# A change to a kernel

A Trainium2 kernel in raw Bass. Each change is traced through the code before it is run; then its result is given, and at the end why.

## The inputs

From the reference program:

~~~python
D_MODEL = 1024
BATCH = 1
SEQ = 256
DEPTH = 2
DEC_BATCH = 8
DEC_SEQ = 16
PAST_LEN = 128
CHUNK = 64
N_META = 16
MIX_WIDTH = D_MODEL
ATTN_WIDTH = MIX_WIDTH // 2
POOL_WIDTH = MIX_WIDTH - ATTN_WIDTH
HEAD_DIM = 64
N_HEADS = ATTN_WIDTH // (2 * HEAD_DIM)
POOL_WINDOWS = (2, 4, 8, 16)
N_POOL_GROUPS = len(POOL_WINDOWS)
POOL_GROUP_WIDTH = POOL_WIDTH // N_POOL_GROUPS
POOL_STATE = max(POOL_WINDOWS) - 1
IN_COLS = 3 * ATTN_WIDTH + POOL_WIDTH
N_EXPERTS = 16
N_EXPERT_GROUPS = 4
EXPERTS_PER_GROUP = N_EXPERTS // N_EXPERT_GROUPS
TOP_K = 2
D_EXPERT = D_MODEL // 2
Q_BLOCK = 128
ALPHA = (2 * DEPTH) ** 0.25
BETA = (8 * DEPTH) ** -0.25
LN_EPS = 1e-5
kernel_name = 'hybrid_stream_diffattn_pool_grouped_moe'
_drawn_inputs = setup_inputs
def setup_inputs(seed: int = 0) -> dict:
    key = jax.random.key(seed)
    ks = jax.random.split(key, 24)
    f32 = jnp.float32
    def nrm(k, shape, scale):
        return jax.random.normal(k, shape, f32) * scale
    v_col_scale = jnp.ones((IN_COLS,), f32).at[2 * ATTN_WIDTH:3 * ATTN_WIDTH].set(BETA)
    return {
        'x_prompt': nrm(ks[0], (BATCH, SEQ, D_MODEL), 1.0),
        'x_sample': nrm(ks[1], (DEC_BATCH, DEC_SEQ, D_MODEL), 1.0),
        'cache_k': nrm(ks[2], (DEPTH, DEC_BATCH, PAST_LEN, N_HEADS, 2 * HEAD_DIM), 1.0),
        'cache_v': nrm(ks[3], (DEPTH, DEC_BATCH, PAST_LEN, N_HEADS, 2 * HEAD_DIM), BETA),
        'state_pool': nrm(ks[4], (DEPTH, DEC_BATCH, POOL_STATE, POOL_WIDTH), 1.0),
        'meta_tokens': nrm(ks[5], (N_META, D_MODEL), 1.0),
        'ln_in_g': 1.0 + nrm(ks[6], (D_MODEL,), 0.05),
        'ln_in_b': nrm(ks[7], (D_MODEL,), 0.02),
        'w_in': nrm(ks[8], (DEPTH, D_MODEL, IN_COLS), D_MODEL ** -0.5) * v_col_scale,
        'lambda_qk': nrm(ks[9], (DEPTH, 4, HEAD_DIM), 0.1),
        'subln_w': 1.0 + nrm(ks[10], (DEPTH, 2 * HEAD_DIM), 0.05),
        'w_pool': nrm(ks[11], (DEPTH, N_POOL_GROUPS, POOL_GROUP_WIDTH, POOL_GROUP_WIDTH), POOL_GROUP_WIDTH ** -0.5),
        'pool_scale': 1.0 + nrm(ks[12], (DEPTH, POOL_WIDTH), 0.1),
        'w_out': nrm(ks[13], (DEPTH, MIX_WIDTH, D_MODEL), MIX_WIDTH ** -0.5 * BETA),
        'ln1_g': 1.0 + nrm(ks[14], (DEPTH, D_MODEL), 0.05),
        'ln1_b': nrm(ks[15], (DEPTH, D_MODEL), 0.02),
        'router_w': nrm(ks[16], (D_MODEL, N_EXPERTS), D_MODEL ** -0.5),
        'router_b': nrm(ks[17], (N_EXPERTS,), 0.01),
        'w_gate': nrm(ks[18], (DEPTH, N_EXPERTS, D_MODEL, D_EXPERT), D_MODEL ** -0.5),
        'w_up': nrm(ks[19], (DEPTH, N_EXPERTS, D_MODEL, D_EXPERT), D_MODEL ** -0.5),
        'w_down': nrm(ks[20], (DEPTH, N_EXPERTS, D_EXPERT, D_MODEL), D_EXPERT ** -0.5 * BETA),
        'ln2_g': 1.0 + nrm(ks[21], (DEPTH, D_MODEL), 0.05),
        'ln2_b': nrm(ks[22], (DEPTH, D_MODEL), 0.02),
    }
def setup_inputs(seed=0):
    import zlib
    import numpy as np
    out = dict(_drawn_inputs(seed))
    spreads = {}
    factors = {}
    for name, (base, spread) in spreads.items():
        noise = np.random.default_rng([zlib.crc32(name.encode()), seed]).standard_normal(out[name].shape)
        drawn = base * np.exp(spread * noise) if base else spread * noise
        out[name] = __import__('jax').numpy.asarray(drawn.astype(out[name].dtype))
    for name, factor in factors.items():
        out[name] = (out[name] * factor).astype(out[name].dtype)
    return out
~~~

## The kernel

This version passes the check below. Parts that the changes do not touch are left out, as marked.

~~~python
from contextlib import ExitStack
import numpy as np
import concourse.bass as bass
from concourse import mybir
F32 = mybir.dt.float32
F32R = mybir.dt.float32r
I32 = mybir.dt.int32
U32 = mybir.dt.uint32
ALU = mybir.AluOpType
ACT = mybir.ActivationFunctionType
X = mybir.AxisListType.X
DEPTH, D, NMETA, SEQ, DB, DS, PAST = 2, 1024, 16, 256, 8, 16, 128
P = 128
KT = D // P
HEADS, HD = 4, 64
AW = HEADS * 2 * HD
NTOK = NMETA + SEQ + DB * DS
TC = [16, 144, 272, 0]
TN = [128, 128, 128, 16]
DEC = TC[2]
NE, NG, EPG = 16, 4, 4
# ... lines 22 to 30 left out
NEG = -1e30
# ... lines 32 to 37 left out
C_ID, C_LN, C_HALF, C_EARLY = 0, 128, 128 + 16 * NORMS, 130 + 16 * NORMS
C_TRI = C_EARLY
C_ONE, C_D1, C_D0, C_DD, C_DM = C_TRI + 128, C_TRI + 256, C_TRI + 528, C_TRI + 672, C_TRI + 928
C_IOTA = C_TRI + 1056
C_PG, C_ROW, C_POOL = (C_IOTA + n for n in (128, 132, 148))
C_SUB, C_SCALE, C_RW, C_RB, C_END = (C_POOL + n for n in (64, 66, 74, 202, 218))
# ... lines 44 to 65 left out
    for col, first, n in ((C_D1, 128, 272), (C_D0, 0, 144)):
# ... lines 67 to 86 left out
def tiles_of(l):
    return range(4) if l + 1 < DEPTH else range(3)
# ... lines 89 to 126 left out
def program(nc, t, o):
    ctx = ExitStack()
    with ctx:
        start = {}
        def sb(name, shape, dt=F32):
            out = ctx.enter_context(nc.sbuf_tensor(name, shape, dt))
            start[name] = nc.sbuf_base - 4 * int(np.prod(shape[1:]))
            return out
# ... lines 135 to 138 left out
        PS = ctx.enter_context(nc.psum_tensor("PS", [P, 8, 512], F32))
        ring = sb("ring", [P, SLOTS, CH])
        H = sb("H", [P, 4, D])
        FT = sb("FT", [P, KT, NTOK])
        QK = sb("QK", [P, 2 * HEADS * NTOK])
        CT = sb("CT", [P, C_END - 0])
        M = sb("M", [P, 7216])
        N = sb("N", [P, 4885])
# ... lines 147 to 151 left out
        stats = sb("stats", [P, 4, 16])
# ... lines 153 to 155 left out
        ident, tri, ones = (CT[:, c:c + P] for c in (C_ID, C_TRI, C_ONE))
# ... lines 157 to 180 left out
        hot = [N[:, 1300 + 512 * k:1812 + 512 * k].rearrange("p (t s) -> p t s", t=4) for k in range(2)]
        vals = N[:, 2324:2708].rearrange("p (t k n) -> p t k n", t=4, k=2)
        place = N[:, 2708:2716].rearrange("p (t k) -> p t k", t=4)
        mask = N[:, 2716:2780].rearrange("p (t e) -> p t e", t=4)
        oh = N[:, 272:400].rearrange("p (t k e) -> p t k e", t=4, k=2)
        ex = [N[:, 172 + 16 * i:188 + 16 * i] for i in range(4)]
        wide_p = N[:, 236:268].rearrange("p (k e) -> p k e", k=2)
        pick_p, psum_p = N[:, 268:270], N[:, 270:271]
        sel, t0, wide2 = N[:, 32:48], N[:, 48:64], N[:, 64:96].rearrange("p (k e) -> p k e", k=2)
        pairs6 = N[:, 96:120].rearrange("p (g n) -> p g n", g=NG)
        score, tied, pen = N[:, 120:124], N[:, 124:128], N[:, 128:132]
        top8, e12 = N[:, 132:140], N[:, 140:142]
        negmax, esum = N[:, 142:146], N[:, 146:150]
# ... lines 194 to 201 stand in the diff
        rw = CT[:, C_RW:C_RW + KT * NE].rearrange("p (k e) -> p k e", k=KT)
        rb_ = CT[:, C_RB:C_RB + NE]
        xg = [M[:, 1024 * i:1024 * i + 1024] for i in range(2)]
        x_hi = [rounded(f"x_hi{i}", "M", 2048 + 1024 * i, 1024) for i in range(2)]
        x_lo = [rounded("x_lo0", "N", 3840, 1024), rounded("x_lo1", "DD", 0, 1024)]
        w_hi = [rounded(f"w_hi{i}", buf, at, SUB) for i, (buf, at) in
                enumerate((("QK", 0), ("N", 2816), ("QK", SUB), ("QK", 2 * SUB)))]
# ... lines 209 to 211 left out
        FTlo = rounded("FTlo", "FT", 0, KT * NTOK)[:, :].rearrange("p (k n) -> p k n", k=KT)
        wo_hi = [rounded(f"wo_hi{i}", "ring", s * CH, CH)[:, :].rearrange("p (k n) -> p k n", k=KT)
                 for i, s in enumerate((1, 4))]
# ... lines 215 to 261 left out
        xo_hi, xo_lo, wo_hi_done, wo_lo_done = sem("xo_hi"), sem("xo_lo"), sem("wo_hi_done"), sem("wo_lo_done")
# ... lines 263 to 265 left out
        op_ps, res_done = sem("op_ps"), sem("res_done")
        xs_out = sem("xs_out")
        lg_ps, lg_max, ex_done, mask_done, rank_ps, rank_read = (
            sem("lg_ps"), sem("lg_max"), sem("ex_done"), sem("mask_done"), sem("rank_ps"), sem("rank_read"))
        hot_done, idx_in, idx_ps, idx_ready, routed = (
            sem("hot_done"), sem("idx_in"), sem("idx_ps"), sem("idx_ready"), sem("routed"))
# ... lines 272 to 290 left out
        seat0_done, shared = sem("seat0_done"), sem("shared")
# ... lines 292 to 333 left out
        def xo_rows(k, j):
            c = slice(TC[j], TC[j] + TN[j])
            lo = OTlo[:, k, c] if k < HEADS else D4lo[:, k - HEADS, c]
            return (XOq if k < 2 and TN[j] == P else XOhi)[:, k, c], lo
        def out_bank(n):
            return (0, 2, 0, 6)[n]
# ... lines 340 to 352 stand in the diff
        DVE_TURNS = 4
        def sum_count(l, n):
            return sum(len(order(LN2[m])) for m in range(l)) + n + 1
# ... lines 356 to 361 left out
        def turn_rows(n, half, rows):
# ... lines 363 to 370 left out
        def _(sp):
# ... lines 372 to 427 left out
            for l in range(DEPTH):
# ... lines 429 to 431 left out
                for s in (1, 3, 2) if l > 0 else range(4):
                    load_in(l, s, more if l > 0 else 0, rb)
                    if l == 0 and s == 0:
# ... lines 435 to 439 left out
                        sp.dma_start(CT[:, C_EARLY:C_END], t["table"][:, C_EARLY:C_END]).then_inc(consts_in, 16)
                for half, s in enumerate(OUT_SLOT):
                    sp.wait_ge(proj_ps, 16 * l + 1 + max(POS[4 * s + c] for c in range(4)))
                    load(s, t["w_out"][l, :, 512 * half:512 * half + 512].rearrange("(k p) n -> p k n", p=P))
                    if l == 0:
                        if half == 0:
                            sp.wait_ge(zeros_set, 1)
                        sp.dma_start(ys[half][0:768, :].rearrange("(a p) n -> p a n", p=64),
                                     zeros.unsqueeze(1).broadcast_to([64, 12, D])).then_inc(ys_zero, 16)
# ... lines 449 to 470 left out
        def _(pe):
# ... lines 472 to 485 left out
            def turn_sum(l, n):
                q = LN1[l]
                j = order(q)[n]
                pe.wait_ge(res_done, 4 * l + n + 1)
                pe.wait_ge(hx_dve, TURNED[q] + n)
                pe.wait_ge(hx_act, TURNED[q] + n)
                for ks in (range(DVE_TURNS), range(DVE_TURNS, KT)):
                    for k in ks:
                        bank, at = turned_at(q, n, k)
                        mm = pe.transpose(PS[:, bank, at:at + TN[j]], H[0:TN[j], j, k * P:(k + 1) * P],
                                          ident[0:TN[j], 0:TN[j]])
                    mm.then_inc(hx_ps, 1)
# ... lines 498 to 505 left out
                                      H[0:TN[j], j, k * P:(k + 1) * P], ident[0:TN[j], 0:TN[j]])
                mm.then_inc(h_turned, 1)
            def logits(l, n):
# ... lines 509 to 518 stand in the diff
                tiles = order(LN1[l])
# ... lines 520 to 534 stand in the diff
                j = tiles[n]
                if wide:
                    pe.wait_ge(shared, 4 * l + n + 1)
                c = slice(0, (3 if wide else 2) * NE)
                for k in range(2):
                    mm = pe.matmul(PS[:, bank, c], hot[k][0:TN[j], j, :], vals[0:TN[j], j, k, c],
                                   start=(n == 0 and k == 0), stop=(n == len(tiles) - 1 and k == 1),
                                   skip_group_check=True)
# ... lines 543 to 554 stand in the diff
                    e, n = emptied(l, i - 2)
                    pe.wait_ge(task_act if e == "act" else task_dve, n)
                return 4 + i % 2
# ... lines 558 to 714 left out
            def out_part(l, n, ks, halves=(0, 1), first=False, last=False):
                j = order(LN1[l])[n]
                for k in ks:
                    hi, lo = xo_rows(k, j)
                    for half in halves:
                        out = PS[0:TN[j], out_bank(n) + half, :]
                        w, low = (a[:, k % 2, :] for a in wo(half, k // 2)[1:])
                        pe.matmul(out, hi, w, start=(first and k == ks[0]), stop=False)
                        pe.matmul(out, hi, low, start=False, stop=False)
                        mm = pe.matmul(out, lo, w, start=False, stop=(last and k == ks[-1]))
                if last:
                    mm.then_inc(op_ps, 1)
            def out_early(l, j):
                if j == 11:
                    pe.wait_ge(proj_sb, 16 * (l + 1))
                    pe.wait_ge(xo_lo, xo_count(l, "heads01"))
                    pe.wait_ge(wo_lo_done, wo_count(l, 1, 0))
                    out_part(l, 0, (0, 1), first=True)
                if j == 12:
                    pe.wait_ge(wo_lo_done, wo_count(l, 1, 3))
                    for g in range(3):
                        pe.wait_ge(xo_lo, xo_count(l, f"pool{g}"))
                        out_part(l, 0, (4 + g,))
                if j == 13:
                    pe.wait_ge(score_max, BASE[l] + len(UNITS[l]))
                    out_part(l, 1, (0, 1), halves=(0,), first=True)
                    pe.wait_ge(xo_lo, xo_count(l, "pool3"))
                    out_part(l, 0, (7,))
                if j == 14:
                    pe.wait_ge(xo_lo, xo_count(l, "head2"))
                    pe.wait_ge(wo_lo_done, wo_count(l, 1, 1))
                    out_part(l, 0, (2,))
            def attention(l, rb):
# ... lines 748 to 770 left out
                pe.wait_ge(xo_lo, xo_count(l, "frames0"))
# ... lines 772 to 774 left out
            def out_proj(l):
                tiles = order(LN1[l])
                out_part(l, 1, (0, 1), halves=(1,), first=True)
                out_part(l, 1, (4, 5))
                pe.wait_ge(o_scaled, BASE[l] + 12)
                o_turned(l, 11)
                turn_sum(l, 0)
                out_part(l, 1, (6, 7))
                if l == 0:
                    o_turned(l, 12)
# ... lines 785 to 790 stand in the diff
                    out_part(l, n, (4, 5, 6), first=True)
                    turn_sum(l, n - 1)
                    rank(l, n - 2)
                    out_part(l, n, (7,))
                    logits(l, n - 1)
                    out_part(l, n, (0, 1))
                    out_part(l, n, (2, 3), last=True)
            def first_x(l, n):
                tiles = order(LN1[l])
                j = tiles[n]
                pe.wait_ge(h_done, ln_count(LN1[l], n))
# ... lines 802 to 809 left out
            def keys_turned(l, heads):
                pe.wait_ge(res_done, 4 * l + len(order(LN1[l])) - 1)
                for h in heads:
                    if h >= 1:
                        pe.wait_ge(k_kept, HEADS * l + h)
                    bank = key_bank(l)
                    for x in range(4):
                        mm = pe.transpose(PS[0:TN[x], bank, x * P:(x + 1) * P], kT[:, h, TC[x]:TC[x] + TN[x]], ident)
                    mm.then_inc(k_turned, 1)
            def route(l):
# ... lines 820 to 835 stand in the diff
                keys_turned(l, (3,))
# ... lines 837 to 844 stand in the diff
                    gathered = PAIRS * (rb + r) + i + 1
                    pe.wait_ge(xg_in[par], 16 * (gathered - l - 1 if par == 0 else gathered))
                    if not (isinstance(i, int) and i == 0 and par == 0):
# ... lines 848 to 1011 left out
            for l in range(DEPTH):
# ... lines 1013 to 1019 left out
                with pe.If(more > 0):
                    pe.wait_ge(sum_kept[l], len(tiles_of(l)))
                    with pe.Fori(1, R) as r:
# ... lines 1023 to 1025 left out
                        mm.then_inc(idx_ps, 1)
# ... lines 1027 to 1032 left out
        def _(dve):
            steps = [0]
            def did(ins):
                steps[0] += 1
                ins.then_inc(dve_step, 1)
                return steps[0]
            def after(n):
                dve.wait_ge(dve_step, n)
            def then(ins):
                after(did(ins))
            def ln_front(q, j):
# ... lines 1044 to 1049 left out
                dve.tensor_scalar(st[:, 14:15], st[:, 13:14], EPS, None, ALU.add).then_inc(ln_var, 1)
            def ln_z(n):
                j = order(0)[n]
                rows = TN[j]
# ... lines 1054 to 1065 left out
            def ln_h_shift(q, n, src, gained_at):
                j = order(q)[n]
                after(gained_at)
                dve.scalar_tensor_tensor(H[0:TN[j], j, :], src, stats[0:TN[j], j, 15:16], gb[0:TN[j], 1, :], ALU.mult,
                                         ALU.add).then_inc(h_done, 1)
# ... lines 1071 to 1088 left out
            def router_gained(l):
                q = LN1[l]
                for out, c in ((rwg, C_LN + 16 * q), (rwb, C_LN + 16 * q + KT)):
                    last = did(dve.tensor_tensor(out[:, :, :], rw, CT[:, c:c + KT].unsqueeze(2).broadcast_to([P, KT, NE]),
                                                 ALU.mult))
                after(last)
                for k, x in enumerate((rwg, rwb)):
                    last = did(dve.tensor_reduce(rw_sum[:, k, :], x[:, :, :].rearrange("p k e -> p e k"), X, ALU.add))
                after(last)
                dve.sem_inc(rw_gained, 1)
            def offsets(l, n):
                j = order(LN1[l])[n]
                p = slice(0, TN[j])
# ... lines 1102 to 1108 stand in the diff
                c = slice(TC[j], TC[j] + TN[j])
                dve.wait_ge(ft_hi, n + 1)
                dve.tensor_tensor(FTlo[:, :, c], FT[:, :, c], FThi[:, :, c].bitcast(F32), ALU.subtract
                                  ).then_inc(ft_lo[0], 1)
            def w_split(l, n):
                w, lo = w_chunk(CHUNK_ORDER[n])
                dve.wait_ge(wp_hi_done, 16 * l + n + 1)
                dve.tensor_tensor(lo, w, wp(n).bitcast(F32), ALU.subtract).then_inc(wp_lo_done, 1)
            def wo_split(l, half, quarter):
                w, hi, lo = wo(half, quarter)
                dve.wait_ge(wo_hi_done, wo_count(l, half, quarter))
                dve.tensor_tensor(lo, w, hi.bitcast(F32), ALU.subtract).then_inc(wo_lo_done, 1)
            def front(l, i):
# ... lines 1122 to 1127 left out
                if kind == "meta":
# ... lines 1129 to 1133 left out
                    dve.tensor_tensor(xm, xm, mx.unsqueeze(2).broadcast_to([NMETA, 8, NMETA]),
                                      ALU.subtract).then_inc(score_max, 1)
# ... lines 1136 to 1188 left out
            def o_scale(l, i):
                dve.wait_ge(rs_done, BASE[l] + i + 1)
                if UNITS[l][i][0] == "meta":
# ... lines 1192 to 1195 left out
                    after(c)
# ... lines 1197 to 1203 left out
            def qz_filled(l, h):
                dve.wait_ge(proj_sb, 16 * l + POS[chunk_of(Q_, h)] + 1)
                q = qT[:, h, DEC:NTOK].rearrange("p (c o t) -> p c o t", o=2, t=DS)
# ... lines 1207 to 1213 stand in the diff
                dve.wait_ge(lg_ps, 4 * l + n + 1)
                after(offset_at)
# ... lines 1216 to 1223 stand in the diff
                s4 = sel[p].rearrange("p (g e) -> p g e", g=NG)
                c = did(dve.tensor_tensor(pairs6[p, :, 0:3], s4[:, :, 0:3], s4[:, :, 1:4], ALU.add))
                c = did(dve.tensor_tensor(pairs6[p, :, 3:5], s4[:, :, 0:2], s4[:, :, 2:4], ALU.add))
                c = did(dve.tensor_tensor(pairs6[p, :, 5:6], s4[:, :, 0:1], s4[:, :, 3:4], ALU.add))
                after(c)
                then(dve.tensor_reduce(score[p], pairs6[p], X, ALU.max))
                then(dve.tensor_reduce(best[p, 0:1], score[p], X, ALU.max))
                then(dve.scalar_tensor_tensor(tied[p], score[p], best[p, 0:1], CT[p, C_PG:C_PG + NG], ALU.is_ge,
                                              ALU.mult))
                then(dve.tensor_reduce(first[p, 0:1], tied[p], X, ALU.max))
                then(dve.tensor_scalar(pen[p], tied[p], first[p, 0:1], NEG, ALU.not_equal, ALU.mult))
                then(dve.tensor_tensor(t0[p].rearrange("p (g e) -> p g e", g=NG), s4,
                                       pen[p].unsqueeze(2).broadcast_to([TN[j], NG, EPG]), ALU.add))
                then(dve.max(top8[p], t0[p]))
                then(dve.max_index(where8[p], top8[p], t0[p]))
                then(dve.tensor_copy(e12[p], where8[p, 0:2]))
                then(dve.tensor_tensor(oh[p, j], CT[p, C_IOTA:C_IOTA + NE].unsqueeze(1).broadcast_to([TN[j], 2, NE]),
                                       e12[p].unsqueeze(2).broadcast_to([TN[j], 2, NE]), ALU.is_equal))
                dve.tensor_tensor(mask[p, j, :], oh[p, j, 0, :], oh[p, j, 1, :], ALU.add).then_inc(mask_done, 1)
                rows = CT[p, C_ROW + 4 * j:C_ROW + 4 * j + 4].rearrange("p (k h) -> p k h", k=2)
                for h in range(2):
                    then(dve.tensor_tensor(vals[p, j, :, NE * h:NE * h + NE], oh[p, j],
                                           rows[:, :, h:h + 1].broadcast_to([TN[j], 2, NE]), ALU.mult))
            def made_hot(l, n, placed_at):
                j = order(LN1[l])[n]
                p = slice(0, TN[j])
                after(placed_at)
                for k in range(2):
                    last = dve.tensor_scalar(hot[k][p, j, :], CT[p, C_IOTA:C_IOTA + P], place[p, j, k:k + 1], None,
                                             ALU.is_equal)
                last.then_inc(hot_done, 1)
# ... lines 1255 to 1264 stand in the diff
                dve.sem_inc(rank_read, 1)
                placed_at = did(dve.tensor_reduce(place[p, j, :], wide2[p], X, ALU.add))
                if n + 1 == len(order(LN1[l])):
                    made_hot(l, n, placed_at)
                    then(dve.tensor_tensor(counts[p], rank, mask[p, j, :], ALU.add))
                return placed_at
            def index(rb, r, bank):
                dve.wait_ge(idx_ps, rb + r + 1)
                dve.tensor_scalar(idx[:, :, :], PS[:, bank, 0:2 * NE].rearrange("p (k e) -> p k e", k=2), FAR, None,
                                  ALU.add).then_inc(idx_ready, 1)
                return dve.tensor_copy(seat_gate, PS[:, bank, 2 * NE:3 * NE])
            def last_share(l, partial):
                dve.wait_ge(share_ps, l + 1)
                after(partial)
                dve.tensor_tensor(seat_gate, seat_gate, PS[:, 5, 0:NE], ALU.add).then_inc(share_in, 1)
# ... lines 1280 to 1300 left out
            def moe_round(l, rb, r, seated):
# ... lines 1302 to 1315 left out
                def split_up(i, par, n, js):
                    E = 16 * (rb + r) + 2 * i + par
                    for j in js:
                        w, lo = quarter(3 * par + n, j)
                        dve.wait_ge(up_hi, 8 * E + 4 * n + j + 1)
                        dve.tensor_tensor(lo, w, w_hi[j][:, :].bitcast(F32), ALU.subtract).then_inc(up_lo, 1)
# ... lines 1322 to 1344 left out
                def first_rest():
                    dve.wait_ge(end_hi, 3 * l + 1)
                    dve.scalar_tensor_tensor(ob_lo[0][:, :].rearrange("p (b n) -> p b n", b=2), PS[:, 5:7, :],
                                             seat_gate[:, NE - 2:NE - 1],
                                             ob_hi[0][:, :].bitcast(F32).rearrange("p (b n) -> p b n", b=2),
                                             ALU.mult, ALU.subtract).then_inc(o_sb, 1)
                def last_rest(half):
                    c = slice(512 * half, 512 * half + 512)
                    dve.wait_ge(end_hi, 3 * l + 2 + half)
                    dve.scalar_tensor_tensor(ob_lo[1][:, c], PS[:, half, :], seat_gate[:, NE - 1:NE],
                                             ob_hi[1][:, c].bitcast(F32), ALU.mult, ALU.subtract).then_inc(end_lo, 1)
# ... lines 1356 to 1358 left out
                def end_places():
                    groups = [(slice(0, P), slice(0, 3))] + ([(slice(0, NMETA), slice(3, 4))] if l == 0 else [])
                    for p, T in groups:
                        shape = [p.stop, T.stop - T.start, 2, 2]
# ... lines 1363 to 1466 left out
            def shifted(l, n, c):
# ... lines 1468 to 1471 left out
                dve.scalar_tensor_tensor(H[p, j, :], gained_rows[n % 2][p], stats[p, j, 15:16], gb_two[p, 1, :],
                                         ALU.mult, ALU.add).then_inc(h_done, 1)
# ... lines 1474 to 1482 left out
            def other_rounds(l, rb, R):
# ... lines 1484 to 1488 left out
                dve.wait_ge(sum_kept[l], len(tiles_of(l)))
# ... lines 1490 to 1492 left out
                dve.wait_ge(rest_in[l], 32 * len(tiles_of(l)))
                dve.memset(PS[:, :, :], 0.0).then_inc(sum_kept[l], 1)
                dve.wait_ge(sum_kept[l], len(tiles_of(l)) + 1)
# ... lines 1496 to 1562 left out
            for l in range(DEPTH):
# ... lines 1564 to 1567 left out
                for j in range(16):
# ... lines 1569 to 1581 left out
                    if 1 <= j <= units:
                        back(l, j - 1)
                    if j == 4:
# ... lines 1585 to 1590 stand in the diff
                    b = out_bank(n)
                    st = stats[0:rows, j, :]
                    last = n + 1 == len(tiles)
                    c = did(dve.scalar_tensor_tensor(H[0:rows, j, :], H[0:rows, j, :], ALPHA,
                                                     PS[0:rows, b:b + 2, :].rearrange("p k n -> p (k n)"), ALU.mult,
                                                     ALU.add, accum_out=st[:, 13:14] if last else None))
                    after(c)
# ... lines 1598 to 1604 stand in the diff
                    if n == 0 and l == 0:
                        o_scale(l, 12)
                    if n > 0 and n + 1 < len(tiles):
                        gained_at = ln_h_gain(q, n, gained1[n % 2][0:rows])
                        turned_sum(q, n)
                    else:
                        turned_sum(q, n)
                        gained_at = ln_h_gain(q, n, gained1[n % 2][0:rows])
                    dve.wait_ge(ln_rstd, ln_count(q, n))
# ... lines 1614 to 1622 stand in the diff
                done = steps[0]
                if l + 1 < DEPTH:
                    with dve.If(more > 0):
                        other_rounds(l, rb, R)
                    closing(l)
                else:
                    with dve.If(more < 1):
                        closing(l)
                    steps[0] = done
# ... lines 1632 to 1636 left out
        def _(act):
# ... lines 1638 to 1640 left out
            def load_ck(l, h):
# ... lines 1642 to 1645 left out
                act.dma_start(M[:, 0:1024], t["cache_k"][l, h]).then_inc(ck_in, 16)
            def load_cv(l, h):
                if h > 0:
                    act.wait_ge(cv_used, HEADS * l + h)
                act.dma_start(M[:, 1024:2048], t["cache_v"][l, h]).then_inc(cv_in, 16)
# ... lines 1651 to 1666 left out
            def ft_split(q, n):
# ... lines 1668 to 1671 left out
                act.activation(FThi[:, :, c], FT[:, :, c], ACT.Copy).then_inc(ft_hi, 1)
# ... lines 1673 to 1680 left out
            def squared_rows(l, n):
# ... lines 1682 to 1686 left out
                act.activation(square_rows[p], H[p, j, :], ACT.Square, bias=stats[p, j, 13:14], accum_out=stats[p, j, 14:15]).then_inc(ln_var, 1)
            def squared_last(l, j):
                p = slice(0, TN[j])
                act.wait_ge(last_mean, l + 1)
                act.activation(square_rows[p], H[p, j, :], ACT.Square, scale=-1.0, bias=stats[p, j, 12:13],
                               accum_out=stats[p, j, 14:15]).then_inc(ln_var, 1)
# ... lines 1693 to 1757 left out
            def pooled(l, g):
# ... lines 1759 to 1762 left out
                act.activation(D4[:, g, :], PS[:, bank, 0:NTOK], ACT.Copy,
                               scale=CT[:, C_SCALE + 4 * l + g:C_SCALE + 4 * l + g + 1]).then_inc(task_act, 1)
            def exps(l, i):
# ... lines 1766 to 1768 left out
                if kind == "meta":
                    xm = x[0:NMETA].rearrange("p m n -> p (m n)")[:, 0:128]
                    act.activation(xm, xm, ACT.Exp, scale=SCALE).then_inc(exp_done, 1)
# ... lines 1772 to 1774 left out
                for m in range(2):
                    last = act.activation(x[:, m, 0:n], x[:, m, 0:n], ACT.Exp, bias=sm[:, 2 + m:3 + m], scale=SCALE,
                                          accum_out=sm[:, 4 + m:5 + m])
                last.then_inc(exp_done, 1)
            def squared(l, i):
# ... lines 1780 to 1784 left out
                else:
# ... lines 1786 to 1788 left out
                    last = act.activation(squares, PS[:, 6 + i % 2, 0:P], ACT.Square, scale=P ** -0.5,
                                          accum_out=ssq[:, i:i + 1])
# ... lines 1791 to 1958 left out
            act.dma_start(CT[:, 0:C_EARLY], t["table"][:, 0:C_EARLY]).then_inc(early_in, 16)
# ... lines 1960 to 1973 left out
            for l in range(DEPTH):
# ... lines 1975 to 1978 left out
                for m in CHUNKS_AT[-1]:
# ... lines 1980 to 1982 left out
                    if l == 0 and POS[m] == 0:
                        act.wait_ge(lam_sum, DEPTH)
                        act.activation(lam[:, 2:6], lam[:, 2:6], ACT.Exp).then_inc(lam_exp, 1)
# ... lines 1986 to 2030 left out
                load_gb(LN1[l], t["ln1_g"][l], t["ln1_b"][l])
                mixed(l, 11)
                xo_split(l, "decode", ("o", 11))
                last = len(order(LN1[l])) - 1
                for n, j in enumerate(order(LN1[l])):
                    if n == last:
                        squared_last(l, j)
                    turned_sum(LN1[l], n)
                    if n == last:
                        k_rows(l, (0, 1))
# ... lines 2041 to 2050 stand in the diff
                more = act.value_load(more_rounds[0:1, 0:1], min_val=0, max_val=3)
                R = more + 1
                with act.If(more < 1):
# ... lines 2054 to 2064 left out
        def _(pool):
            steps = [0]
            def then(ins):
                steps[0] += 1
                ins.then_inc(pool_step, 1)
                pool.wait_ge(pool_step, steps[0])
# ... lines 2071 to 2090 left out
            def results_added(l):
                pool.wait_ge(h_scaled, l + 1)
                for k in range(2):
                    for j in order(LN2[l]):
                        if k == 1:
                            pool.wait_ge(y_in[j], 32 * l + 16)
                        pool.dma_start(H[0:TN[j], j, :], result_rows(l, k, j), accum_op=ALU.add).then_inc(y_in[j], 16)
            def rest_added(l):
                for k in range(2):
                    for j in tiles_of(l):
                        pool.dma_start(H[0:TN[j], j, :], result_rows(l, k, j), accum_op=ALU.add).then_inc(rest_in[l], 16)
                    pool.wait_ge(rest_in[l], 16 * (k + 1) * len(tiles_of(l)))
# ... lines 2103 to 2120 left out
            def pooling_means(l, g):
# ... lines 2122 to 2129 left out
                pool.tensor_tensor(D4[:, g, DEC:NTOK].rearrange("p (b n) -> p b n", b=DB),
                                   win[:, EXT:EW].rearrange("p (b n) -> p b n", b=DB)[:, :, STATE:STATE + DS],
                                   dec[:, :, STATE:STATE + DS], ALU.subtract).then_inc(d4_done, 1)
            def xo_rest(l, what):
                x, hi, lo = xo(what)
                pool.wait_ge(xo_hi, xo_count(l, what))
                pool.tensor_tensor(lo, x, hi.bitcast(F32), ALU.subtract).then_inc(xo_lo, 1)
# ... lines 2137 to 2147 left out
            def share(l, n):
                j = order(LN1[l])[n]
                p = slice(0, TN[j])
                pool.wait_ge(mask_done, 4 * l + n + 1)
                then(pool.tensor_tensor(wide_p[p], oh[p, j], ex[n][p].unsqueeze(1).broadcast_to([TN[j], 2, NE]),
                                        ALU.mult))
                for m in (8, 4, 2):
                    then(pool.tensor_tensor(wide_p[p, :, 0:m], wide_p[p, :, 0:m], wide_p[p, :, m:2 * m],
                                            ALU.add))
                then(pool.tensor_tensor(pick_p[p], wide_p[p, :, 0], wide_p[p, :, 1], ALU.add))
                then(pool.tensor_tensor(psum_p[p], pick_p[p, 0:1], pick_p[p, 1:2], ALU.add))
                then(pool.tensor_tensor(psum_p[p], psum_p[p], half[p, 0:1], ALU.pow))
                then(pool.tensor_tensor(psum_p[p], psum_p[p], psum_p[p], ALU.mult))
                then(pool.tensor_tensor(gates[p, j, :], pick_p[p], psum_p[p].broadcast_to([TN[j], 2]), ALU.mult))
                pool.tensor_tensor(vals[p, j, :, 2 * NE:3 * NE], oh[p, j], gates[p, j, :].unsqueeze(2).broadcast_to([TN[j], 2, NE]),
                                   ALU.mult).then_inc(shared, 1)
            def rows_out(l, n):
                j = order(LN1[l])[n]
                pool.wait_ge(h_done, ln_count(LN1[l], n))
                pool.dma_start(xs[P * j:P * j + TN[j], :], H[0:TN[j], j, :]).then_inc(xs_out, 16)
# ... lines 2168 to 2208 left out
            for l in range(DEPTH):
# ... lines 2210 to 2236 left out
                tiles = order(LN1[l])
                for n in range(len(tiles)):
                    ln_power(LN1[l], n)
                    if n == 0:
                        if l == 0:
# ... lines 2242 to 2252 stand in the diff
                moe_round(l, rb, 0, True)
                pool.wait_ge(routed, l + 1)
                more = pool.value_load(more_rounds[0:1, 0:1], min_val=0, max_val=3)
                R = more + 1
                done = steps[0]
                with pool.If(more < 1):
                    for n in range(len(tiles_of(l))):
                        row_power(l, n)
                steps[0] = done
                with pool.Else():
                    for j in tiles_of(l):
                        pool.wait_ge(y_in[j], 32 * (l + 1))
                    pool.dma_start(ys[l][0:768, :].rearrange("(a p) n -> p a n", p=64),
                                   zeros.unsqueeze(1).broadcast_to([64, 12, D])).then_inc(ys_again[l], 16)
# ... lines 2267 to 2306 left out
    for name, shape in _OUTS:
# ... lines 2308 to 2311 left out
~~~

## The check

Each version is built for the chip and then run in the instruction-level simulator with its race detector on. The run must end, and the outputs must be finite and agree with the reference within bounds. A version can fail by a data race, a semaphore race, a deadlock, NaN or inf, wrong values, a read of memory that it has not written, or a refusal by the build. The simulator fills memory that was never written with NaN and refuses most reads of bytes that still belong to an earlier tile.

## Change 1, to the kernel above

~~~diff
--- before.py
+++ after.py
@@ -194,8 +194,17 @@
         rcp, best, first, pick, psum, total = (N[:, 150 + 2 * i:152 + 2 * i] for i in range(6))
         many = N[:, 162:166]
         counts = N[:, 0:16]
+        TWO = slice(1, 4, 2)
+        lgt2, sel2, t2, offset2 = (M[:, c:c + 32].rearrange("p (t e) -> p t e", t=2) for c in (3648, 3680, 3712, 3744))
+        pairs2 = M[:, 3776:3824].rearrange("p (g n) -> p g n", g=2 * NG)
+        score2, tied2, pen2 = (M[:, c:c + 8].rearrange("p (t g) -> p t g", t=2) for c in (3824, 3832, 3840))
+        top2 = M[:, 3848:3864].rearrange("p (t n) -> p t n", t=2)
+        rcp2, best2, first2 = M[:, 3864:3866], M[:, 3866:3868], M[:, 3868:3870]
+        e12_2 = M[:, 3870:3874].rearrange("p (t k) -> p t k", t=2)
+        ex2 = N[:, 188:220].rearrange("p (t e) -> p t e", t=2)
         seat0 = N[:, 788:1300].rearrange("p (t s) -> p t s", t=4)
         where8 = sb("where8", [P, 8], U32)
+        where2 = sb("where2", [P, 2, 8], U32)
         rwg, rwb = sb("rwg", [P, KT, NE]), sb("rwb", [P, KT, NE])
         rw_sum, rw_all = sb("rw_sum", [P, 2, NE]), sb("rw_all", [P, 2, NE])
         offset, lgt, mean_rstd = sb("offset", [P, NE]), sb("lgt", [P, NE]), sb("mean_rstd", [P, 4])
@@ -340,13 +349,19 @@
         def xo_count(l, what):
             return len(XO) * l + list(XO).index(what) + 1
         def order(q):
-            return (0, 1, 3, 2) if q == 0 else tuple(tiles_of((q - 1) // 2))
+            return (0, 1, 3, 2) if q <= 1 else tuple(tiles_of((q - 1) // 2))
         def ln_count(q, n):
             return sum(len(order(p)) for p in range(q)) + n + 1
         def key_bank(l):
             return 6 * (len(order(LN1[l])) % 2)
         def rank_bank(l, n):
             return 4 if n + 1 == len(order(LN1[l])) else 5
+        def two(l, n):
+            return l == 0 and n in (1, 2)
+        def logit_at(l, n):
+            return NE if l == 0 and n == 2 else 0
+        def rank_at(l, n):
+            return 64 + logit_at(l, n)
         LN1 = [1, 3]
         LN2 = [2, 4]
         TURNED = [0, 4, 8, 8]
@@ -509,10 +524,11 @@
                 j, q = order(LN1[l])[n], LN1[l]
                 pe.wait_ge(hx_dve, TURNED[q] + n + 1)
                 pe.wait_ge(hx_act, TURNED[q] + n + 1)
-                if n >= 1:
+                if n >= 1 and logit_at(l, n) == 0:
                     pe.wait_ge(ex_done, 4 * l + n)
+                c = logit_at(l, n)
                 for k in range(KT):
-                    mm = pe.matmul(PS[0:TN[j], 4, 0:NE], FT[:, k, TC[j]:TC[j] + TN[j]], rwg[:, k, :], start=(k == 0),
+                    mm = pe.matmul(PS[0:TN[j], 4, c:c + NE], FT[:, k, TC[j]:TC[j] + TN[j]], rwg[:, k, :], start=(k == 0),
                                    stop=(k == KT - 1))
                 mm.then_inc(lg_ps, 1)
             def rank(l, n):
@@ -520,15 +536,16 @@
                 j = tiles[n]
                 bank = rank_bank(l, n)
                 pe.wait_ge(ex_done, 4 * l + n + 1)
-                if n >= 1:
+                c = slice(rank_at(l, n), rank_at(l, n) + NE)
+                if n >= 1 and logit_at(l, n) == 0:
                     pe.wait_ge(rank_read, 4 * l + n)
                 pe.wait_ge(mask_done, 4 * l + n)
                 for m in range(n):
                     i = tiles[m]
-                    pe.matmul(PS[0:TN[j], bank, 64:64 + NE], ones[0:TN[i], 0:TN[j]], mask[0:TN[i], i, :], start=(m == 0),
+                    pe.matmul(PS[0:TN[j], bank, c], ones[0:TN[i], 0:TN[j]], mask[0:TN[i], i, :], start=(m == 0),
                               stop=False)
                 pe.wait_ge(mask_done, 4 * l + n + 1)
-                pe.matmul(PS[0:TN[j], bank, 64:64 + NE], tri[0:TN[j], 0:TN[j]], mask[0:TN[j], j, :], start=(n == 0),
+                pe.matmul(PS[0:TN[j], bank, c], tri[0:TN[j], 0:TN[j]], mask[0:TN[j], j, :], start=(n == 0),
                           stop=True).then_inc(rank_ps, 1)
             def index_part(l, n, bank, wide):
                 tiles = order(LN1[l])
@@ -543,12 +560,12 @@
                 return mm
             def last_share(l):
                 last = len(order(LN1[l])) - 1
-                for n in (last - 1, last):
+                for n in range(1, last + 1):
                     j = order(LN1[l])[n]
                     pe.wait_ge(shared, 4 * l + n + 1)
                     for k in range(2):
                         mm = pe.matmul(PS[:, 5, 0:NE], hot[k][0:TN[j], j, :], vals[0:TN[j], j, k, 2 * NE:3 * NE],
-                                       start=(n < last and k == 0), stop=(n == last and k == 1))
+                                       start=(n == 1 and k == 0), stop=(n == last and k == 1))
                 mm.then_inc(share_ps, 1)
             def task_bank(l, i):
                 if i >= 2:
@@ -785,6 +802,21 @@
                 logits(l, 0)
                 pe.wait_ge(xo_lo, xo_count(l, "frames1"))
                 out_part(l, 1, (2, 3), last=True)
+                if l == 0:
+                    pe.wait_ge(res_done, 4 * l + 1)
+                    pe.wait_ge(xo_lo, xo_count(l, "meta"))
+                    out_part(l, 2, (4, 5, 6), first=True)
+                    turn_sum(l, 1)
+                    rank(l, 0)
+                    out_part(l, 2, (7,))
+                    logits(l, 1)
+                    out_part(l, 2, (0, 1, 2, 3), last=True)
+                    out_part(l, 3, (4, 5, 6), first=True)
+                    turn_sum(l, 2)
+                    out_part(l, 3, (7, 0))
+                    logits(l, 2)
+                    out_part(l, 3, (1, 2, 3), last=True)
+                    return
                 for n in range(2, len(tiles)):
                     pe.wait_ge(res_done, 4 * l + n - 1)
                     pe.wait_ge(xo_lo, xo_count(l, "decode" if n == 2 else "meta"))
@@ -820,16 +852,16 @@
                 last = len(order(LN1[l])) - 1
                 pe.wait_ge(hx_dve, TURNED[LN1[l]] + last)
                 pe.wait_ge(hx_act, TURNED[LN1[l]] + last)
-                rank(l, last - 1)
+                for n in range(1, last):
+                    rank(l, n)
                 first_x(l, 0)
                 turn_sum(l, last)
                 for n in range(1, last - 1):
                     first_x(l, n)
                 keys_turned(l, (0,))
                 logits(l, last)
-                pe.wait_ge(hot_done, 4 * l + last - 1)
-                for n in range(last - 1):
-                    index_part(l, n, key_bank(l) + 1, True)
+                pe.wait_ge(hot_done, 4 * l + 1)
+                index_part(l, 0, key_bank(l) + 1, True)
                 keys_turned(l, (1,))
                 keys_turned(l, (2,))
                 first_x(l, last - 1)
@@ -837,8 +869,9 @@
                 rank(l, last)
                 first_x(l, last).then_inc(xt_ps, 1)
                 pe.wait_ge(hot_done, 4 * l + last + 1)
-                index_part(l, last - 1, key_bank(l) + 1, False)
-                index_part(l, last, key_bank(l) + 1, False).then_inc(idx_ps, 1)
+                for n in range(1, last + 1):
+                    mm = index_part(l, n, key_bank(l) + 1, False)
+                mm.then_inc(idx_ps, 1)
             def moe_round(l, rb, r, seated):
                 def turn_x(i, par):
                     E = 16 * (rb + r) + 2 * i + par
@@ -1102,7 +1135,8 @@
                 if n == 0:
                     dve.wait_ge(rw_in, l + 1)
                 then(dve.tensor_tensor(mean_rstd[p, j:j + 1], stats[p, j, 12:13], stats[p, j, 15:16], ALU.mult))
-                return did(dve.scalar_tensor_tensor(offset[p], rw_all[p, 0, :], mean_rstd[p, j:j + 1], rw_all[p, 1, :],
+                out = offset2[p, n - 1] if two(l, n) else offset[p]
+                return did(dve.scalar_tensor_tensor(out, rw_all[p, 0, :], mean_rstd[p, j:j + 1], rw_all[p, 1, :],
                                                     ALU.mult, ALU.subtract))
             def ft_rest(q, n):
                 j = order(q)[n]
@@ -1207,7 +1241,57 @@
                 for odd in range(2):
                     last = dve.tensor_copy(qz[:, h, :, odd, DS * odd:DS * odd + DS], q[:, :, odd, :])
                 last.then_inc(qz_done, 1)
-            def choose(l, n, offset_at, placed_at):
+            def choose_two(l, offset_at, placed_at):
+                n, tiles = 1, (order(LN1[l])[1], order(LN1[l])[2])
+                dve.wait_ge(lg_ps, 4 * l + 3)
+                after(offset_at)
+                for m, j in enumerate(tiles):
+                    p = slice(0, TN[j])
+                    c = did(dve.scalar_tensor_tensor(lgt2[p, m], PS[p, 4, NE * m:NE * m + NE], stats[p, j, 15:16],
+                                                     offset2[p, m], ALU.mult, ALU.subtract))
+                after(c)
+                dve.tensor_reduce(negmax[:, TWO], lgt2, X, ALU.max, negate=True).then_inc(lg_max, 2)
+                made_hot(l, 0, placed_at)
+                dve.wait_ge(ex_done, 4 * l + 3)
+                then(dve.reciprocal(rcp2, esum[:, TWO]))
+                for m in range(2):
+                    c = did(dve.scalar_tensor_tensor(sel2[:, m], ex2[:, m], rcp2[:, m:m + 1], rb_, ALU.mult, ALU.add))
+                after(c)
+                s8 = sel2.rearrange("p t (g e) -> p (t g) e", g=NG)
+                c = did(dve.tensor_tensor(pairs2[:, :, 0:3], s8[:, :, 0:3], s8[:, :, 1:4], ALU.add))
+                c = did(dve.tensor_tensor(pairs2[:, :, 3:5], s8[:, :, 0:2], s8[:, :, 2:4], ALU.add))
+                c = did(dve.tensor_tensor(pairs2[:, :, 5:6], s8[:, :, 0:1], s8[:, :, 3:4], ALU.add))
+                after(c)
+                then(dve.tensor_reduce(score2.rearrange("p t g -> p (t g)"), pairs2, X, ALU.max))
+                then(dve.tensor_reduce(best2, score2, X, ALU.max))
+                for m in range(2):
+                    c = did(dve.scalar_tensor_tensor(tied2[:, m], score2[:, m], best2[:, m:m + 1], CT[:, C_PG:C_PG + NG],
+                                                     ALU.is_ge, ALU.mult))
+                after(c)
+                then(dve.tensor_reduce(first2, tied2, X, ALU.max))
+                for m in range(2):
+                    c = did(dve.tensor_scalar(pen2[:, m], tied2[:, m], first2[:, m:m + 1], NEG, ALU.not_equal, ALU.mult))
+                after(c)
+                then(dve.tensor_tensor(t2.rearrange("p t (g e) -> p (t g) e", g=NG), s8,
+                                       pen2.rearrange("p t g -> p (t g)").unsqueeze(2).broadcast_to([P, 2 * NG, EPG]),
+                                       ALU.add))
+                for m in range(2):
+                    c = did(dve.max(top2[:, m], t2[:, m]))
+                after(c)
+                for m in range(2):
+                    c = did(dve.max_index(where2[:, m], top2[:, m], t2[:, m]))
+                after(c)
+                then(dve.tensor_copy(e12_2, where2[:, :, 0:2]))
+                shape = [P, 2, 2, NE]
+                iota = CT[:, C_IOTA:C_IOTA + NE].unsqueeze(1).unsqueeze(1).broadcast_to(shape)
+                then(dve.tensor_tensor(oh[:, TWO], iota, e12_2.unsqueeze(3).broadcast_to(shape), ALU.is_equal))
+                dve.tensor_tensor(mask[:, TWO], oh[:, TWO, 0, :], oh[:, TWO, 1, :], ALU.add).then_inc(mask_done, 2)
+                rows = CT[:, C_ROW + 4:C_ROW + 20].rearrange("p (t x) -> p t x", t=2)[:, :, 0:4].rearrange(
+                    "p t (k h) -> p t k h", k=2)
+                for h in range(2):
+                    then(dve.tensor_tensor(vals[:, TWO, :, NE * h:NE * h + NE], oh[:, TWO],
+                                           rows[:, :, :, h:h + 1].broadcast_to(shape), ALU.mult))
+            def choose(l, n, offset_at, placed):
                 j = order(LN1[l])[n]
                 p = slice(0, TN[j])
                 e = ex[n][p]
@@ -1216,8 +1300,8 @@
                 then(dve.scalar_tensor_tensor(lgt[p], PS[p, 4, 0:NE], stats[p, j, 15:16], offset[p], ALU.mult,
                                               ALU.subtract))
                 dve.tensor_reduce(negmax[p, j:j + 1], lgt[p], X, ALU.max, negate=True).then_inc(lg_max, 1)
-                if n >= 1:
-                    made_hot(l, n - 1, placed_at)
+                for m, placed_at in placed:
+                    made_hot(l, m, placed_at)
                 dve.wait_ge(ex_done, 4 * l + n + 1)
                 then(dve.reciprocal(rcp[p, 0:1], esum[p, j:j + 1]))
                 then(dve.scalar_tensor_tensor(sel[p], e, rcp[p, 0:1], rb_[p], ALU.mult, ALU.add))
@@ -1255,10 +1339,12 @@
             def seat(l, n):
                 j = order(LN1[l])[n]
                 p = slice(0, TN[j])
-                rank = PS[p, rank_bank(l, n), 64:64 + NE]
-                dve.wait_ge(rank_ps, 4 * l + n + 1)
+                rank = PS[p, rank_bank(l, n), rank_at(l, n):rank_at(l, n) + NE]
+                dve.wait_ge(rank_ps, 4 * l + (3 if two(l, n) else n + 1))
                 dve.tensor_scalar(seat0[p, j, :], CT[p, C_IOTA:C_IOTA + P], rank[:, 0:1], mask[p, j, 0:1],
                                   ALU.is_equal, ALU.mult).then_inc(seat0_done, 1)
+                if two(l, n):
+                    after(steps[0])
                 c = did(dve.tensor_tensor(wide2[p], oh[p, j],
                                           rank.unsqueeze(1).broadcast_to([TN[j], 2, NE]), ALU.mult))
                 after(c)
@@ -1585,6 +1671,7 @@
                         router_gained(l)
                 q = LN1[l]
                 tiles = order(q)
+                placed = []
                 for n, j in enumerate(tiles):
                     rows = TN[j]
                     dve.wait_ge(op_ps, 4 * l + n + 1)
@@ -1598,7 +1685,7 @@
                     dve.sem_inc(res_done, 1)
                     if last:
                         dve.tensor_scalar(st[:, 12:13], st[:, 13:14], 1.0 / D, None, ALU.mult).then_inc(last_mean, 1)
-                        placed_at = seat(l, n - 1)
+                        placed = [(m, seat(l, m)) for m in range(1, n)]
                         dve.wait_ge(last_mean, l + 1)
                     else:
                         ln_front(q, j)
@@ -1614,9 +1701,17 @@
                     dve.wait_ge(hx_ps, 2 * (TURNED[q] + n) + 2)
                     ln_h_shift(q, n, gained1[n % 2][0:rows], gained_at)
                     offset_at = offsets(l, n)
-                    if not last:
-                        placed_at = seat(l, n - 1) if n >= 1 else 0
-                    choose(l, n, offset_at, placed_at)
+                    if n == 1:
+                        placed = [(0, seat(l, 0))]
+                    if n == 1 and l == 0:
+                        dve.memset(lgt2, 0.0)
+                        dve.memset(ex2, 1.0)
+                        then(dve.memset(esum[:, TWO], 1.0))
+                    if two(l, n):
+                        if n == 2:
+                            choose_two(l, offset_at, placed[0][1])
+                    else:
+                        choose(l, n, offset_at, placed)
                 seat(l, len(tiles) - 1)
                 more = moe_round(l, rb, 0, True)
                 R = more + 1
@@ -2041,10 +2136,14 @@
                     if l == 0 and n == 0:
                         mixed(l, 12)
                         xo_split(l, "meta", ("o", 12))
-                    p = slice(0, TN[j])
-                    act.wait_ge(lg_max, 4 * l + n + 1)
-                    act.activation(ex[n][p], lgt[p], ACT.Exp, bias=negmax[p, j:j + 1],
-                                   accum_out=esum[p, j:j + 1]).then_inc(ex_done, 1)
+                    if l == 0 and n == 1:
+                        continue
+                    for m in (1, 2) if l == 0 and n == 2 else (n,):
+                        i = order(LN1[l])[m]
+                        p = slice(0, TN[i])
+                        act.wait_ge(lg_max, 4 * l + n + 1)
+                        act.activation(ex[m][p], lgt2[p, m - 1] if two(l, m) else lgt[p], ACT.Exp,
+                                       bias=negmax[p, i:i + 1], accum_out=esum[p, i:i + 1]).then_inc(ex_done, 1)
                 k_rows(l, (2,))
                 moe_round(l, rb, 0, True)
                 act.wait_ge(routed, l + 1)
@@ -2242,11 +2341,14 @@
                             xo_rest(l, "meta")
                         pool.wait_ge(cv_used, HEADS * (l + 1))
                         pool.memset(M[:, 0:2048], 0.0).then_inc(xg_zero, 1)
-                    if n >= 1:
-                        if n + 1 < len(tiles):
-                            share(l, n - 1)
+                    if n == 1:
+                        share(l, 0)
+                    if 1 <= n < 3:
                         rows_out(l, n - 1)
-                rows_out(l, len(tiles) - 1)
+                for n in range(1, len(tiles) - 2):
+                    share(l, n)
+                for n in range(2, len(tiles)):
+                    rows_out(l, n)
                 share(l, len(tiles) - 2)
                 pool.wait_ge(xg_zero, l + 1)
                 pool.wait_ge(xs_out, 64 * l + 16 * len(tiles_of(l)))
~~~

### Trace

1. Hunks in order.
- New M views `lgt2` to `e12_2` (M 3648:3874), `ex2` (N 188:220), tensor `where2`.
- `order(1)` becomes (0,1,3,2); helpers `two`, `logit_at`, `rank_at`.
- `logits`: bank 4 columns 16:32 for l=0, n=2, without the `ex_done` wait.
- `rank`: columns 80:96 for that tile, without the `rank_read` wait.
- `last_share`: n from 1.
- `out_proj`: own l=0 sequence.
- `route`: ranks 1..last-1; only tile 0 wide.
- `offsets` writes `offset2`.
- `choose_two` added; `choose` takes a list.
- `seat`: new columns and waits.
- DVE loop: seats moved, three memsets.
- ACT: exps of n=1, 2 together.
- Pool: `share` and `rows_out` reordered.

2. Views. For l=0 the tiles are j = 0,1,3,2 with rows 128,128,16,128. `TWO` selects j=1 and j=3, which are n=1 and n=2. `ex2` N 188:220 equals `ex[1]` (188:204) and `ex[2]` (204:220). The `rows` view takes C_ROW+4:+8 and C_ROW+12:+16, that is j=1 and j=3; its declared end C_ROW+20 stays inside CT. The M views are disjoint from each other. `xg` ends at 2048, `x_hi[1]` covers M 3072:4096 and overlaps them. Its writer in `moe_round` is left out, as are other M aliases.

3. Bank 4, l=0. `logits(0,1)` keeps `ex_done >= 1`, which follows DVE's read of tile 0's logits. `logits(0,2)` writes columns 16:32 with `start=True`; this clears bits only, and group 1 is already complete. DVE reads both after `lg_ps >= 3`. `logits(0,3)` waits `ex_done >= 3`, which follows `lg_max` reaching 3 and so both reads. No reader overlaps a write.

4. Bank 5. `rank(0,0)` is read by `seat(0,0)` at n=1. `rank(0,1)` waits `rank_read >= 1`. `rank(0,2)` writes 80:96 unguarded, but `seat(0,1)` and `seat(0,2)` both wait `rank_ps >= 3`. `last_share` covers n=1..last, matching `index_part(..., False)` for the same n. Its call site is left out.

5. Semaphore counts, l=0. `lg_max`: 1, then +2 gives 3, then 4. ACT waits 1, 3, 3, 4. `mask_done`: 1, 3, 4; `rank(0,1)` waits 1 and 2, pool `share(0,1)` waits 2. These are met only by the jump to 3, a single increment. `ex_done` reaches 4. `hot_done`: `made_hot(0,0)` in `choose_two` gives 1, `choose(0,3)` gives 2 and 3, the last seat gives 4; PE waits 1 and 4. For l=1, `placed` holds seat 0 at n=1, then seat 1 at n=2 (`range(1, 2)`), giving 5, 6, 7; PE waits 5 and 4+2+1 = 7. The totals agree.

6. Deadlock? PE: `turn_sum(0,2)` needs `res_done >= 3`, from `op_ps` 3, issued earlier. `logits(0,2)` needs `hx_dve` and `hx_act` at TURNED+3, both produced before `choose_two` and before ACT's exps. `out_part(0,3,last)` follows. DVE at n=3 increments `res_done`, then `seat(0,1)` waits `rank_ps >= 3`. The ranks open `route` and need `ex_done` 3, `mask_done` 3, `rank_read` 1, all produced earlier. Pool for l=0: `share(0,0)`, rows 0, 1, `share(0,1)`, rows 2, 3, `share(0,2)`; l=1: share 0, row 0, row 1, row 2, share 1. Every row is sent once. No cycle appears.

7. Unwritten partitions 16:128 of the meta half in `choose_two`. `lgt2` is memset to 0, `ex2` and `esum[:, TWO]` to 1, so `negmax`, `rcp2` and `sel2` are finite, and later tiles are written on all 128 partitions. `offset2` and `stats` are read on `p` only. The PSUM read uses `p`. No unwritten read arises.

8. Memsets against ACT. `then(memset esum)` completes before `offsets(0,2)` and before `lg_max`, so ACT's writes of `ex[1]`, `ex[2]`, `esum` come later. ACT's only earlier router exp touches `ex[0]` and `esum` column 0. Only the third memset increments `dve_step`; `lgt2` and `ex2` rely on a later same-queue instruction's increment, as `made_hot`'s first write does with `last.then_inc`. Is `lgt2`'s M range free at n=1? The alias lines are left out.

9. `wide2` reuse. `seat(0,1)` and `seat(0,2)` now run back to back. The reduce of seat 1 reads `wide2` under `did`; seat 2 waits `after(steps[0])` before rewriting it. Closed. For l=1, `seat(1,0)` is followed by `choose`, with its `then` chain, before `seat(1,1)`. The last seat follows `choose`. At n=1, l=0 `seat(0,0)` is followed by a `then`.

10. `made_hot` ordering: `after(placed_at)` per tile. In `choose(0,3)` it reads `place[p,1]` and `place[p,3]`, both waited. `choose(1,1)` makes hot 0 once; the list is replaced before n=2.

11. `seat` reads of `mask[p,j]`. The mask write increments `mask_done`, and `rank_ps` follows PE's wait on it. `vals` columns 0:32 are written under `then`, before the next `hot_done` increment. `index_part(0,0,wide)` waits `hot_done >= 1`, after `choose(0,0)`, and `shared >= 1`.

12. Pool `share(0,1)` reads `ex[1]`, `oh[p,1]` after `mask_done`, which follows `ex_done >= 3`. The `shared` order is n=0, 1, 2, then presumably 3 on left-out lines. Pool delays `share(0,1)` until after `ln_power(1,3)`; `last_share` waits on it.

13. Output banks. n=2 uses banks 0, 1 after `res_done >= 1`. n=3 uses 6, 7 with no new wait; the old n=3 had `res_done >= 2` and an `xo_lo` wait. `turn_sum(0,1)` already waited `res_done >= 2`. Does the single `xo_count(l, "meta")` wait cover "decode"? ACT issues `xo_split(l, "decode")` before the loop and "meta" at n=0, and the pool runs `xo_rest(l, "meta")` inside the loop; the counter is positional, so meta's count includes decode. `XO` itself is left out. Banks 6, 7 were read by `squared` and `o_scale`; the meta split follows `mixed(0,12)`.

14. `index_part` accumulation. `start` is set only at n=0, columns 0:48; later tiles add on 0:32 in bank `key_bank+1` = 1, with `keys_turned` in bank 0. Bank 1 was read by the n=2 residual; `keys_turned` waits `res_done >= 3`. `first_x` now meets n=2 as j=3; most of its body and `turned_at` are left out, but order 0 already used this permutation.

15. Legality. `memset` on a strided `esum` view, 4-D `tensor_tensor` with broadcast steps (three free dims), `max` over 16 elements, and `then_inc(..., 2)` from DVE. The Trainium skill does not say that a compute increment above 1 is refused by the build. `where2` adds 64 bytes per partition; the total cannot be formed.

16. Weighing. No printed line gives a certain fault. The riskiest new access is the unguarded `rank(0,2)` and `logits(0,2)` into shared banks, closed by `rank_ps >= 3` and `lg_ps >= 3`. Residual risk lies in unseen aliases of M 3648:3874 and in the unsignalled memsets. The forecast is a pass.

Verdict before the run: it passes the check (chance of passing: 66 in 100).

### Result

The version passed the check.

## Why change 1 passed

A near version failed with a data race:

~~~text
PsumBankConflict: PSUM bank conflict (core 0): DVE READ(PS) and the earlier PE WRITE(PS) both use PSUM bank 5, partitions 0-31, and nothing orders them: the earlier instruction is PE instruction #923 and engine DVE is only synchronized with PE instructions through #920.
Prior Instruction I-1879 :  PE Matmult wait:S[mask_done]>=3 out=[dt.float32@PS_set+2640:[[4096, 16], [1, 16]]] in=[dt.float32@N_set+2764:[[4885, 16], [1, 16]], dt.float32@CT_set+194:[[1616, 16], [1, 16]]] start_tensor_calc=False stop_tensor_calc=True tile_size=(32, 32) tile_position=(0, 0)  update:S[rank_ps]++1
[cut]
~~~

From that version to this one:

~~~diff
--- before.py
+++ after.py
@@ -1341,5 +1341,5 @@
                 p = slice(0, TN[j])
                 rank = PS[p, rank_bank(l, n), rank_at(l, n):rank_at(l, n) + NE]
-                dve.wait_ge(rank_ps, 4 * l + n + 1)
+                dve.wait_ge(rank_ps, 4 * l + (3 if two(l, n) else n + 1))
                 dve.tensor_scalar(seat0[p, j, :], CT[p, C_IOTA:C_IOTA + P], rank[:, 0:1], mask[p, j, 0:1],
                                   ALU.is_equal, ALU.mult).then_inc(seat0_done, 1)
~~~

The exposed place is PSUM bank 5 in layer 0. The change drops the `rank_read` wait where `logit_at(l, n)` is nonzero, so `rank(0,2)` writes columns 80:96 straight after `rank(0,1)` wrote 64:80. In the kernel before the change, `pe.wait_ge(rank_read, 4 * l + n)` held each rank behind the previous seat's reads. The guard is now `dve.wait_ge(rank_ps, 4 * l + (3 if two(l, n) else n + 1))`: both seats wait for 3, after both ranks.

The near version waited `4 * l + n + 1`, which is 2 for `seat(0,1)`. Its message decodes to the last matmul of `rank(0,2)`:
- Output offset 2640 is 5×512+80, on 16 partitions.
- Input 2764 is `mask` (2716) plus 48, tile j=3.
- The wait is `mask_done` >= 3.

DVE was synchronized through #920 only; the three matmuls of `rank(0,2)` account for the distance to #923. The reader is not printed and is likely the `seat0` instruction of `seat(0,1)`, reading column 64 (`rank[:, 0:1]`).

The rule comes from the Trainium skill, "PSUM — Partial Sum Buffer": two engines on one bank and 32-partition quadrant collide even at disjoint columns. The message agrees, naming bank 5, partitions 0-31. Neither version was run on a chip.

The trace in hindsight. Step 4 decided it: `rank(0,2)` is unguarded, and both seats wait `rank_ps >= 3`.

Step 5 is false in "met only by the jump to 3": the `mask_done` wait of 1 is met by the increment in `choose(0,0)`; of the three waits listed there, the jump meets only the two waits of 2.

Steps 2, 8, 13 and 14 rested on left-out lines (M aliases, `XO`, `first_x`). The run settles those and the two unsignalled memsets for the checker.

On step 15, the build accepted increments of 2, while the Trainium skill, "Trainium Kernel Development and Optimization", lists compute increments as 1; on a chip this is not run.

To carry over. When a change packs two tiles' matmul results into different columns of one PSUM bank and drops the writer's wait, check that the first tile's reader now waits for the count of the last write into that bank and quadrant.
